# A change to a kernel

A Trainium2 kernel in raw Bass. Each change is traced through the code before it is run; then its result is given, and at the end why.

## The inputs

From the reference program:

~~~python
D_MODEL = 1024
BATCH = 1
SEQ = 512
DEPTH = 1
N_META = 16
BLOCK = 128
N_PAD = BLOCK - N_META
EPS = 1e-6
N_BRANCH = 4
SB_DIM = 64
SB_HEADS = D_MODEL // 128
SB_W = SB_HEADS * SB_DIM
RET_QK = 64
RET_V = 128
RET_HEADS = D_MODEL // 256
RET_QK_W = RET_HEADS * RET_QK
RET_V_W = RET_HEADS * RET_V
RW_DIM = 64
RW_HEADS = D_MODEL // 128
RW_W = RW_HEADS * RW_DIM
RW_W_LORA = 64
RW_A_LORA = 64
RW_V_LORA = 32
RW_G_LORA = 128
RW_IN = 3 * RW_W + RW_W_LORA + RW_A_LORA + RW_G_LORA
RW_LN_EPS = 64e-5
SW_DIM = 64
SW_QH = D_MODEL // 128
SW_KVH = SW_QH // 4
SW_G = SW_QH // SW_KVH
SW_Q_W = SW_QH * SW_DIM
SW_KV_W = SW_KVH * SW_DIM
WINDOW = 128
D_FF = 4 * D_MODEL
IN_SIZES = (SB_W, SB_W, SB_W,
            RET_QK_W, RET_QK_W, RET_V_W, RET_V_W,
            RW_IN,
            SW_Q_W, SW_KV_W, SW_KV_W,
            N_BRANCH * D_MODEL)
N_IN = 3 * SB_W + 2 * RET_QK_W + 2 * RET_V_W + RW_IN + SW_Q_W + 2 * SW_KV_W + N_BRANCH * D_MODEL
def setup_inputs(seed: int = 0) -> dict:
    key = jax.random.key(seed)
    keys = list(jax.random.split(key, 40))
    f32 = jnp.float32
    D = D_MODEL
    def nrm(shape, scale):
        return jax.random.normal(keys.pop(), shape, f32) * scale
    def gain(shape):
        return 1.0 + nrm(shape, 0.05)
    return {
        'x': nrm((BATCH, SEQ, D), 1.0),
        'meta': nrm((N_META, D), 1.0),
        'norm1_g': gain((DEPTH, D)),
        'w_in': nrm((DEPTH, D, N_IN), D ** -0.5),
        'rw_mu': jax.random.uniform(keys.pop(), (DEPTH, RW_IN), f32),
        'rw_w0': jax.random.uniform(keys.pop(), (DEPTH, RW_W), f32, -6.0, -1.0),
        'rw_w2': nrm((DEPTH, RW_W_LORA, RW_W), 0.5 * RW_W_LORA ** -0.5),
        'rw_a0': nrm((DEPTH, RW_W), 0.5),
        'rw_a2': nrm((DEPTH, RW_A_LORA, RW_W), 0.5 * RW_A_LORA ** -0.5),
        'rw_g2': nrm((DEPTH, RW_G_LORA, RW_W), RW_G_LORA ** -0.5),
        'rw_kk': 1.0 + nrm((DEPTH, RW_W), 0.1),
        'rw_ka': 1.0 + nrm((DEPTH, RW_W), 0.1),
        'rw_rk': nrm((DEPTH, RW_HEADS, RW_DIM), 0.1),
        'rw_ln_g': gain((DEPTH, RW_W)),
        'rw_ln_b': nrm((DEPTH, RW_W), 0.02),
        'rw_v0': nrm((DEPTH - 1, RW_W), 0.5),
        'rw_v1': nrm((DEPTH - 1, D, RW_V_LORA), D ** -0.5),
        'rw_v2': nrm((DEPTH - 1, RW_V_LORA, RW_W), 0.5 * RW_V_LORA ** -0.5),
        'sw_qn_g': gain((DEPTH, SW_DIM)),
        'sw_kn_g': gain((DEPTH, SW_DIM)),
        'sw_sink': nrm((DEPTH, SW_QH), 0.5),
        'p_sb': nrm((DEPTH, SB_W, D), SB_W ** -0.5),
        'p_ret': nrm((DEPTH, RET_V_W, D), RET_V_W ** -0.5),
        'p_rw': nrm((DEPTH, RW_W, D), RW_W ** -0.5),
        'p_sw': nrm((DEPTH, SW_Q_W, D), SW_Q_W ** -0.5),
        'w_o': nrm((DEPTH, D, D), D ** -0.5),
        'norm2_g': gain((DEPTH, D)),
        'w_up': nrm((DEPTH, D, D_FF), D ** -0.5),
        'w_down': nrm((DEPTH, D_FF, D), 0.5 * D_FF ** -0.5),
    }
def setup_inputs(seed=0):
    import zlib
    import numpy as np
    out = dict(_drawn_inputs(seed))
    spreads = {}
    factors = {'rw_w2': 8.0,
     'rw_kk': 2.827,
     'rw_ln_g': 4.39,
     'rw_ln_b': 8.0,
     'sw_qn_g': 8.0,
     'sw_kn_g': 8.0,
     'sw_sink': 8.0,
     'norm2_g': 2.855}
    for name, (base, spread) in spreads.items():
        noise = np.random.default_rng([zlib.crc32(name.encode()), seed]).standard_normal(out[name].shape)
        drawn = base * np.exp(spread * noise) if base else spread * noise
        out[name] = __import__('jax').numpy.asarray(drawn.astype(out[name].dtype))
    for name, factor in factors.items():
        out[name] = (out[name] * factor).astype(out[name].dtype)
    return out
~~~

## The kernel

This version passes the check below. Parts that the changes do not touch are left out, as marked.

~~~python
from contextlib import ExitStack
import numpy as np
import concourse.bass as bass
from concourse import mybir
ALU = mybir.AluOpType
ACT = mybir.ActivationFunctionType
AX = mybir.AxisListType
F32 = mybir.dt.float32
F32R = mybir.dt.float32r
P = 128
D = 1024
KD = D // P
T = 512
NB = T // P
N_META = 16
MB = 32
L = MB + T
# ... lines 18 to 21 left out
HD = 64
# ... lines 23 to 26 left out
CH = 64
NCHUNK = 1 + T // CH
LEVELS = 6
NEG = -1.0e30
# ... lines 31 to 40 stand in the diff
RET_POST_FILL = [(0, 1), (1, 2), (1, 2), (2, 2)]
SW_FILL = [(2, 2)] * 2 + [(2, 1)] * 4 + [(1, 1)] * 2
SW_END_FILL = 2
RAW_SLOTS = 3
W_SLOTS = 4
UW = KD * P
def proj_jobs(br):
    return [("proj", br, i) for i in range(KD)]
def gate_jobs(br):
    return [("gate", br, i) for i in range(KD)]
def av_jobs(name):
# ... lines 52 to 62 stand in the diff
PHASE_E = proj_jobs(BRANCH_RET) + gate_jobs(BRANCH_SW)
PHASE_O = [("wo", c, b) for c in range(4) for b in range(NB)]
FH = DFF // P // 2
# ... lines 66 to 69 left out
JOBS = (PHASE_C + PHASE_A + PHASE_B + PHASE_D + PHASE_E + proj_jobs(BRANCH_SW) + PHASE_O + up_jobs(0) +
        down_jobs(0) + up_jobs(1) + down_jobs(1))
JOB_NO = {j: n for n, j in enumerate(JOBS)}
def units_of(job):
# ... lines 74 to 85 stand in the diff
        return [("p", a, b // 2)]
    if kind == "wo":
        return [("w_o", 2 * a), ("w_o", 2 * a + 1)]
    if kind == "up":
        return [("w_up", a * FH + b)]
    c, kk = b
    return [("w_down", a * FH // 2 + kk, c)]
UNITS, UNIT_NO, LAST_JOB = [], {}, {}
for _n, _j in enumerate(JOBS):
    for _u in units_of(_j):
        if _u not in UNIT_NO:
            UNIT_NO[_u] = len(UNITS)
            UNITS.append(_u)
        LAST_JOB[UNIT_NO[_u]] = _n
NU = len(UNITS)
KIND_NO, _c = [], {}
# ... lines 102 to 112 stand in the diff
    for n, u in enumerate(UNITS):
        if u[0] == "p":
            m = ps[u[1]][0][:, 256 * u[2]:256 * u[2] + 256]
        elif u[0] == "w_down":
            m = w_down[0][256 * u[1]:256 * u[1] + 256, 512 * u[2]:512 * u[2] + 512]
        else:
            m = {"w_in": w_in, "w_o": w_o, "w_up": w_up}[u[0]][0][:, P * u[1]:P * u[1] + P]
# ... lines 120 to 167 left out
def build(nc, x, meta, weights, lora, consts, params, gain, out):
    with ExitStack() as ctx:
# ... lines 170 to 189 left out
        h_hi = place("h_hi", [P, KD, L], F32R)
        x_lo = place("x_lo", [P, KD, T], F32R, at=[cursor[0]])
        h_lo = place("h_lo", [P, KD, L], F32R)
        raw = place("raw", [P, RAW_SLOTS, UW])
        w_hi = place("w_hi", [P, W_SLOTS, UW], F32R)
        w_lo = place("w_lo", [P, W_SLOTS, UW], F32R)
# ... lines 196 to 276 left out
        rvm = place("ret_vm", [MB, T], at=at)
# ... lines 278 to 288 left out
        rv = place("ret_v", [P, NB, T], at=at)
# ... lines 290 to 295 left out
        dvmd = place("sw_vmd", [P, 2, 4, HD], at=at)
# ... lines 297 to 299 left out
        dq = place("sw_q", [P, 4, T], at=at)
        dk = place("sw_k", [P, L], at=at)
        dv = place("sw_v", [P, NB, P], at=at)
        assert at[0] <= ret_in_at
        dk2 = place("sw_k2", [P, 2, L], at=[ret_in_at])
        table_at = SBUF_BASE + 4 * CONST_AT["rw_mask"][0]
        assert [k for k in CONSTS][3:6] == ["rw_mask", "levels", "scan_keep"] and \
            CONST_AT["suffix"][0] - CONST_AT["rw_mask"][0] >= 2 * L
        dsq = place("sw_sq", [P, 2, L], at=[table_at])
        assert at[0] <= top
# ... lines 310 to 316 left out
        h2n = place("h2n", [P, NB, D], at=at)
        pst = ctx.enter_context(nc.psum_tensor("pst", [P, 8, 512], F32))
# ... lines 319 to 328 stand in the diff
        swap_in = [sem(f"swap_in{i}") for i in range(2)]
        xb_in = [sem(f"xb_in{b}") for b in range(NB)]
# ... lines 331 to 334 left out
        dense_done = sem("dense_done")
# ... lines 336 to 368 left out
        spill_out = [sem("spill_out0"), sem("spill_out1")]
        gates_in, ret_qk_in, sw_in = sem("gates_in"), sem("ret_qk_in"), sem("sw_in")
        ret_g_in, ret_v_in = sem("ret_g_in"), sem("ret_v_in")
# ... lines 372 to 417 left out
        def h_parts(b):
            if b == NB:
                return [(pst[:, 1, 0:KD * MB].rearrange("p (k c) -> p k c", k=KD), (slice(0, KD), slice(0, MB)), 3)]
            cols, n = slice(MB + P * b, MB + P * b + P), [1, 4, 6, 8][b]
            return [(pst[:, h_bank(b, i), :].rearrange("p (k c) -> p k c", k=4), (slice(4 * i, 4 * i + 4), cols), n + i)
                    for i in range(2)]
        def job_slot(n):
            return n % 2
# ... lines 426 to 588 left out
        def _(pool):
# ... lines 590 to 592 left out
            def low(upto_unit):
                while done[0] < min(upto_unit, NU):
                    u = done[0]
                    pool.wait_ge(hi_ready, u + 1)
                    nc.gpsimd.tensor_tensor(w_lo[:, u % W_SLOTS, :], raw[:, u % RAW_SLOTS, :],
                                            w_hi[:, u % W_SLOTS, :].bitcast(F32), ALU.subtract).then_inc(lo_ready, 1)
                    done[0] += 1
# ... lines 600 to 603 left out
            def sb_values():
                pool.wait_ge(pool_step, 1)
                pool.wait_ge(*emptied(JOB_NO[("av", 1, 0)]))
# ... lines 607 to 609 left out
            def keep_later(v, blocks):
                return nc.gpsimd.affine_select(out=v, in_=v, compare_op=ALU.is_gt, fill=0.0, base=0,
# ... lines 612 to 623 left out
            def sw_values():
                pool.wait_ge(yl_ready, 12)
                pool.wait_ge(zeros_ready, 4)
                nc.gpsimd.memset(dvmd[:], 0.0).then_inc(pool_step, 1)
# ... lines 628 to 634 stand in the diff
                nc.gpsimd.memset(rsz[:], 0.0).then_inc(zeros_ready, 1)
            piece = [FIRST_PIECE[len(PHASE_C)]]
            def pieces(k):
# ... lines 638 to 644 stand in the diff
                pieces(FIRST_PIECE.get(n + k, len(PIECES)) - FIRST_PIECE[n])
            low(UNIT_NO[units_of(PHASE_C[-1])[0]] + W_SLOTS)
            pool.wait_ge(rw_elem, 4)
            pool.wait_ge(table_in, 32)
            pieces(sum(RW_PREP_FILL))
# ... lines 650 to 660 left out
                        ALU.mult).then_inc(m_ready[g], 1)
            for b in range(NB + 1):
# ... lines 663 to 669 stand in the diff
                    pieces(fill["c1"][l] + fill["tu"][l])
                pieces(fill["f"] + fill["wz"] + fill["mn"] + fill["end"])
            pieces(sum(RW_NORM_FILL))
# ... lines 673 to 675 left out
            low(NU)
        @block.scalar
        def _(act):
# ... lines 679 to 684 left out
            def high(upto_unit):
                while units[0] < min(upto_unit, NU):
                    u = units[0]
                    act.wait_ge(raw_in[u % RAW_SLOTS], 16 * (u // RAW_SLOTS + 1))
                    if u >= W_SLOTS:
                        act.wait_ge(dense_done, LAST_JOB[u - W_SLOTS] + 1)
                    nc.scalar.activation(w_hi[:, u % W_SLOTS, :], raw[:, u % RAW_SLOTS, :], ACT.Copy)\
# ... lines 692 to 698 stand in the diff
            def token_scale(b):
                r, src = (P, xt[:, b, :]) if b < NB else (MB, xm[:])
# ... lines 701 to 704 left out
            def token_high(b):
                for src, dst, n in h_parts(b):
                    act.wait_ge(ht_done, n + 1)
                    A(h_hi[:, dst[0], dst[1]], src, ACT.Copy).then_inc(hhi_ready, 1)
# ... lines 709 to 711 left out
            high(1)
# ... lines 713 to 717 left out
            high(2)
            token_high(2)
            token_high(3)
            high(RAW_SLOTS)
            nc.scalar.preload_act_table_set("exp_and_others")
            act.wait_ge(par_ready, 4)
            def c_copy(i):
                n = JOB_NO[PHASE_C[i]]
                act.wait_ge(dense_done, n + 1)
                if i >= 3:
                    act.wait_ge(c_mixed, i - 2)
                A(halves(cbuf[:, i % 3, 1:L + 1]), pair(job_slot(n)), ACT.Copy).then_inc(c_copied, 1)
                after_job(n)
            def rw_prep(t):
# ... lines 732 to 748 left out
                if t == 3:
                    pieces(RW_PREP_FILL[0])
# ... lines 751 to 756 left out
            def pieces(k):
                for _ in range(k):
                    n, part, parts = PIECES[piece[0]]
                    if part == parts - 1:
                        job(n)
                    piece[0] += 1
            def jobs(k):
                n = PIECES[piece[0]][0]
                pieces(FIRST_PIECE.get(n + k, len(PIECES)) - FIRST_PIECE[n])
            def spill_job(n):
                kind, a, b = JOBS[n]
                i, s = SPILL_NO[n], job_slot(n)
                one, buf = pst[:, 2 * s, :], stage[:, i % 2, :]
                if i >= 2:
                    act.wait_ge(spill_out[i % 2], 16 * (i // 2))
                func, scale, rows, to = ACT.Copy, 1.0, P, spill[kind]
                if kind == "bk" or kind == "dk":
                    src, n_ = pair(s), L
                    buf_in = halves(buf)
                    dst = to[:, a, :] if kind == "bk" else to
                else:
# ... lines 778 to 790 stand in the diff
                A(buf_in, src, func, scale=scale).then_inc(spill_copied, 1)
                after_job(n)
                act.wait_ge(spill_copied, i + 1)
                act.dma_start(dst, buf[0:rows, 0:n_]).then_inc(spill_out[i % 2], 16)
# ... lines 795 to 801 stand in the diff
                swap_halves(1)
            def reload_late():
# ... lines 804 to 814 stand in the diff
                one, two = pst[:, 2 * s, :], pair(s)
                if kind in ("aq", "ak", "gate", "up") + SPILLED:
                    act.wait_ge(dense_done, n + 1)
                if kind in SPILLED:
                    spill_job(n)
                    return
                if kind == "aq":
                    A(sb_q[:, a, :], one, ACT.Copy, scale=float(HD) ** -0.5).then_inc(job_out[kind], 1)
                elif kind == "ak":
                    A(halves(sb_k[:, a, :]), two, ACT.Copy).then_inc(job_out[kind], 1)
                elif kind == "gate":
# ... lines 826 to 834 left out
                elif kind == "up":
# ... lines 836 to 840 left out
                    if a == 1 and b == 0:
                        act.wait_ge(dense_done, n)
# ... lines 843 to 857 left out
            def swap_halves(t):
                for to, at_ in ((slice(0, HD), slice(HD, P)), (slice(HD, P), slice(0, HD))):
                    act.dma_start(sb_kx[t % 2][to, :].rearrange("p (a b) -> p a b", a=2),
                                  sb_k[at_, t, MB:].rearrange("p (a b) -> p a b", a=2)[:, :, P:2 * P]).then_inc(swap_in[t % 2], 16)
                    act.dma_start(sb_qx[to, t % 2, :], sb_q[at_, t, P:T]).then_inc(swap_in[t % 2], 16)
# ... lines 863 to 892 left out
            def sb_end(grp):
                for t in (2 * grp, 2 * grp + 1):
                    act.wait_ge(o_done, t + 1)
                    if t == 0:
                        assert PIECES[piece[0]][0] >= y_free(BRANCH_SB)
                        act.wait_ge(dense_done, y_free(BRANCH_SB))
# ... lines 899 to 914 left out
            def ret_norm(h):
# ... lines 916 to 919 left out
                if h == 0:
                    assert PIECES[piece[0]][0] >= y_free(BRANCH_RET)
                    act.wait_ge(dense_done, y_free(BRANCH_RET))
                A(y_hi[:, h, :], ro[:, h, :], ACT.Copy).then_inc(yh_ready, 1)
            def sw_square(i):
                n, src = (T, dq[:, i - 1, :]) if i else (L, dk[:])
                if i == 0:
                    act.wait_ge(sw_in, 48)
# ... lines 928 to 939 left out
            def sw_keys():
                act.wait_ge(dn_ready, 1)
                act.wait_ge(ro_done, NB)
                for kv in range(2):
                    own, other = slice(HD * kv, HD * kv + HD), slice(HD - HD * kv, P - HD * kv)
                    act.dma_start(dk2[other, kv, :], dk[own, :]).then_inc(dk2_in, 16)
# ... lines 946 to 960 left out
            def sw_out(i):
                b, kv = i // 2, i % 2
                act.wait_ge(do_done, i + 1)
                o = pst[:, 6, P:3 * P].rearrange("p (t q) -> p t q", t=2)
                if i < YSW_STEPS:
                    A(ysw[:, 2 * kv:2 * kv + 2, P * b:P * b + P], o, ACT.Copy).then_inc(ysw_ready, 1)
                    return
                if i == YSW_STEPS:
                    assert PIECES[piece[0]][0] >= y_free(BRANCH_SW)
                    act.wait_ge(dense_done, y_free(BRANCH_SW))
                A(y_hi[:, 2 * kv:2 * kv + 2, P * b:P * b + P], o, ACT.Copy).then_inc(yh_ready, 1)
# ... lines 972 to 979 left out
            def merge_tile(k):
                if k == 0:
                    act.wait_ge(dense_done, JOB_NO[("gate", BRANCH_SW, KD - 1)] + 1)
                act.wait_ge(job_out["proj"], 3 * KD + k + 1)
                A(x_hi[:, k, :], merged[:, k, :], ACT.Copy, scale=0.5).then_inc(m_hi, 1)
            def norm2(b):
                if b == 0:
                    act.wait_ge(m_lo, KD)
# ... lines 988 to 991 left out
            def norm2_turn(b):
                for k in range(KD):
# ... lines 994 to 1007 left out
            pieces(RW_PREP_FILL[1])
            for b, (n, c0) in enumerate(rw_blocks):
                m = chunks_of(b)[0][2]
                act.wait_ge(tok_done, 4 * b + 1)
                A(FK[0:n, :, 0, :], pst[0:n, 4, :].rearrange("p (h d) -> p h d", h=RWH), ACT.Copy).then_inc(tok_act, 1)
# ... lines 1013 to 1019 stand in the diff
                        for to, at_, hs, bank in by_parity(b, g):
                            last = A(C1[to, hs, 0:m], two(pst[at_, bank, 0:128])[:, :, 0:m], ACT.Copy)
                        last.then_inc(c1_copied[g], 1)
                    pieces(fill["c1"][l] + fill["tu"][l])
                act.wait_ge(f_done, 2 * b + 1)
                for to, at_, hs, bank in by_parity(b, 0):
                    last = A(FK[to, hs, 1, :], two(pst[at_, bank, 0:128]), ACT.Copy)
                last.then_inc(f_copied[0], 1)
                act.wait_ge(wz_done, 2 * b + 2)
                for to, at_, hs, bank in by_parity(b, 1):
                    last = A(FK[to, hs, :, :], pst[at_, bank, 256:512].rearrange("p (h a d) -> p h a d", h=2, a=2),
                             ACT.Copy)
                last.then_inc(wz_ready[1], 1)
                pieces(fill["f"] + fill["wz"] + fill["mn"] + fill["end"])
                if b == 0:
                    continue
                for ci, (_, col, _) in enumerate(chunks_of(b)):
# ... lines 1037 to 1063 left out
        def _(dve):
# ... lines 1065 to 1141 left out
            def pieces(k):
                for _ in range(k):
                    n, part, parts = PIECES[piece[0]]
                    if part == parts - 1:
                        job(n)
                    piece[0] += 1
# ... lines 1148 to 1150 left out
            def job(n):
# ... lines 1152 to 1154 left out
                if kind in ("av", "proj", "wo"):
                    dve.wait_ge(dense_done, n + 1)
                if kind == "av":
                    cols = slice(2 * P * a, 2 * P * a + 2 * P)
                    if b == 0:
                        dve.wait_ge(yl_ready, 4)
                        V.tensor_copy(sb_vm[:, cols], pst[0:MB, 2 * s, 0:2 * P]).then_inc(job_out[kind], 1)
                    else:
                        V.tensor_copy(sb_v[:, b - 1, cols], pst[:, 2 * s, 0:2 * P]).then_inc(job_out[kind], 1)
# ... lines 1164 to 1175 left out
                elif kind == "wo":
                    dve.wait_ge(x2_in, 16)
                    dst = x2[:, b, 2 * P * a:2 * P * a + 2 * P]
                    V.tensor_tensor(dst, pst[:, 2 * s, 0:2 * P], dst, ALU.add).then_inc(job_out[kind], 1)
# ... lines 1180 to 1186 left out
                elif kind == "down":
                    c, kk = b
                    if kk == FH // 2 - 1:
                        dve.wait_ge(dense_done, n + 1)
                        for blk in range(NB):
                            dst = x2[:, blk, T * c:T * c + T]
                            V.tensor_tensor(dst, pst[:, down_bank(c, blk), :], dst, ALU.add)\
                                .then_inc(job_out["down"], 1)
            def sb_keys():
                dve.wait_ge(zeros_ready, 3)
                dve.wait_ge(*all_out("ak", ("ak", 3, 0)))
# ... lines 1198 to 1229 left out
            def sb_end(grp):
                for t in (2 * grp, 2 * grp + 1):
                    dve.wait_ge(yh_ready, y_count(BRANCH_SB) + t + 1)
# ... lines 1233 to 1239 stand in the diff
                                    C("ret_qdec", P * t, P * t + P).unsqueeze(1).broadcast_to([P, NB, P]),
                                    ALU.mult).then_inc(rqd_ready, 1)
                dve.wait_ge(tanh_done, 3)
                V.scalar_tensor_tensor(out=rg[:], in0=rth[:], scalar=1.0, in1=rg[:], op0=ALU.add, op1=ALU.mult)
            def ret_scores(b):
                n = P if b else MB
                dve.wait_ge(rkt_done, b + 1)
                V.tensor_tensor(rkd[0:n], pst[0:n, 4, 0:2 * P].rearrange("p (h d) -> p h d", h=RETH),
                                C("ret_kdec" if b else "ret_kdec_meta", rows=n).unsqueeze(2).broadcast_to([n, RETH, HD]),
# ... lines 1249 to 1255 left out
            def ret_out(b):
                if b < NB:
# ... lines 1258 to 1262 left out
                    for h in range(RETH):
                        r = slice(HD * (h % 2), HD * (h % 2) + HD)
# ... lines 1265 to 1282 left out
            def sw_keys():
                dve.wait_ge(dn_ready, 1)
                dve.wait_ge(ro_done, NB)
                for kv in range(2):
                    own = slice(HD * kv, HD * kv + HD)
                    V.tensor_copy(dk2[own, kv, :], dk[own, :]).then_inc(keys_copied, 1)
            def sw_scores(i):
                b, kv = i // 2, i % 2
# ... lines 1291 to 1326 left out
            def sw_out(i):
                b, kv = i // 2, i % 2
                if i < YSW_STEPS:
                    return
                ts, cols = slice(2 * kv, 2 * kv + 2), slice(P * b, P * b + P)
# ... lines 1332 to 1346 left out
            def norm2_low(b):
                for k in range(KD):
                    if k % 4 == 0:
                        dve.wait_ge(h2hi_ready, KD * b + k + 4)
# ... lines 1351 to 1434 left out
            for t in range(4):
# ... lines 1436 to 1444 left out
                dve.wait_ge(post_done, 3 * t + 3)
                V.tensor_tensor(y, y, pst[:, 6, :], ALU.mult).then_inc(yf_ready, 1)
# ... lines 1447 to 1453 stand in the diff
                ret_scores=ret_scores, ret_out=ret_out, ret_norm=ret_norm, sw_norm=sw_norm, sw_keys=sw_keys,
                sw_scores=sw_scores, sw_probs=sw_probs, sw_turn=sw_turn, sw_out=sw_out,
                merge_tile=merge_tile, norm2=norm2, norm2_low=norm2_low))
        @block.tensor
        def _(pe):
            M = nc.tensor.matmul
            def wslice(tile, u, k):
                return tile[:, u % W_SLOTS, P * k:P * k + P]
            def product3(out, terms, first=True, final=True):
                for i, ((lh, ll), (rh, rl)) in enumerate(terms):
                    M(out, lh, rh, start=(first and i == 0), stop=False)
                    M(out, lh, rl, start=False, stop=False)
                    last = M(out, ll, rh, start=False, stop=(final and i == len(terms) - 1))
                return last
            def up_product(s, u, k, toks):
                return product3(pst[:, 2 * s, toks], [((wslice(w_hi, u, k), wslice(w_lo, u, k)),
                                                       (x_hi[:, k, toks], x_lo[:, k, toks]))], k == 0, k == KD - 1)
            def job_begin(n, emptied_before=True):
                s = job_slot(n)
                if n >= 2 and emptied_before:
                    pe.wait_ge(*emptied(n - 2))
                pe.wait_ge(lo_ready, UNIT_NO[units_of(JOBS[n])[-1]] + 1)
                return s
            def feature_job(job, cols, part=0, parts=1):
                n = JOB_NO[job]
# ... lines 1479 to 1487 stand in the diff
                        last = product3(pst[:, 2 * s + i, 0:c1 - c0],
                                        [((wslice(w_hi, u, k), wslice(w_lo, u, k)),
                                          (h_hi[:, k, c0:c1], h_lo[:, k, c0:c1]))], k == 0, k == KD - 1)
                if part == parts - 1:
                    last.then_inc(dense_done, 1)
# ... lines 1493 to 1498 left out
            def token_turn(b):
                pe.wait_ge(hn_ready, TOKEN_ORDER.index(b) + 1)
                for k in range(KD):
# ... lines 1502 to 1507 left out
                    if k == KD - 1 or k == 3 and b < NB:
# ... lines 1509 to 1546 left out
            def pieces(k):
                for _ in range(k):
                    n, part, parts = PIECES[piece[0]]
                    job(n, part, parts)
                    piece[0] += 1
            def jobs(k):
                n = PIECES[piece[0]][0]
                pieces(FIRST_PIECE.get(n + k, len(PIECES)) - FIRST_PIECE[n])
            def job(n, part, parts):
                kind, a, b = JOBS[n]
                u = UNIT_NO[units_of(JOBS[n])[0]]
                if kind in ("aq", "bq", "bg", "dq", "gate", "rgate"):
# ... lines 1559 to 1576 stand in the diff
                    us = u % W_SLOTS
                    ws = [slice(2 * P * k + P * (b % 2), 2 * P * k + P * (b % 2) + P) for k in range(4)]
                    product3(pst[:, 2 * s, :], [((w_hi[:, us, ws[k]], w_lo[:, us, ws[k]]), (y_hi[:, k, :], y_lo[:, k, :]))
                                                for k in range(4)]).then_inc(dense_done, 1)
                elif kind == "wo":
                    s = job_begin(n)
                    us = u % W_SLOTS
                    toks = slice(P * b, P * b + P)
                    for k in range(KD):
                        if a == b == 0:
                            pe.wait_ge(m_lo, k + 1)
                        last = product3(pst[:, 2 * s, 0:2 * P].rearrange("p (a f) -> p a f", a=2),
                                        [((x_hi[:, k, toks], x_lo[:, k, toks]),
                                          (w_hi[:, us:us + 2, P * k:P * k + P], w_lo[:, us:us + 2, P * k:P * k + P]))],
                                        k == 0, k == KD - 1)
                    last.then_inc(dense_done, 1)
                elif kind == "up":
                    if a == 1 and b < 2:
                        pe.wait_ge(job_out["down"], 4)
                        s = job_begin(n, emptied_before=False)
                    elif a == 0 and b < 2:
                        s = job_slot(n)
                    else:
                        s = job_begin(n)
                    toks = slice(T // 2 if a == 0 and b < 2 else 0, T)
                    for k in range(KD):
                        if a == b == 0:
                            pe.wait_ge(h2lo_ready, KD * (NB - 1) + k + 1)
                        last = up_product(s, u, k, toks)
                    last.then_inc(dense_done, 1)
                elif kind == "down":
# ... lines 1608 to 1612 left out
                    us = u % W_SLOTS
                    for j in range(2):
                        f = 2 * kk + j
                        ws = slice(T * j, T * j + T)
                        for blk in range(NB):
# ... lines 1618 to 1620 left out
                            toks = slice(P * blk, P * blk + P)
# ... lines 1622 to 1624 left out
                    last.then_inc(dense_done, 1)
# ... lines 1626 to 1696 left out
            def sb_o(h):
# ... lines 1698 to 1703 left out
                if h == 1:
                    pe.wait_ge(*all_out("av", ("av", 1, NB)))
# ... lines 1706 to 1718 left out
                        last.then_inc(o_done, 1)
            def ret_scores(b):
# ... lines 1721 to 1727 stand in the diff
                for t in range(2):
                    last = nc.tensor.transpose(pst[0:n, 4, P * t:P * t + P], rk[:, t, toks], ident)
                last.then_inc(rkt_done, 1)
                if b:
                    if b > 1:
                        pe.wait_ge(rsc_ready, 2 * (b - 1))
                    for h in range(RETH):
                        r = slice(HD * (h % 2), HD * (h % 2) + HD)
                        last = M(pst[:, 5 + h % 2, P * (h // 2):P * (h // 2) + P], rk[r, h // 2, toks],
                                 rq[r, h // 2, P * (b - 1):P * b], start=True, stop=True)
                    last.then_inc(rs_done, 1)
            def ret_out(b):
                n, c0 = rw_blocks[b]
# ... lines 1741 to 1747 stand in the diff
                                 rkd[0:n, h, :], vv[:, P * h:P * h + P], start=True, stop=True)
                    last.then_inc(rkv_done, 1)
                if b:
# ... lines 1751 to 1755 left out
                    for h in range(RETH):
                        o = pst[:, 7 if b % 2 else 1, P * h:P * h + P]
                        M(o, rv[:, b - 1, P * h:P * h + P], rsc[:, h, :], start=True, stop=False)
# ... lines 1759 to 1773 left out
            def sw_scores(i):
                b, kv = i // 2, i % 2
# ... lines 1776 to 1812 left out
            def sw_out(i):
                b, kv = i // 2, i % 2
                pe.wait_ge(dpt_act, i + 1)
                pe.wait_ge(dpt_dve, i + 1)
                if i == 0:
                    pe.wait_ge(sw_in, 48)
# ... lines 1819 to 1835 left out
            def up_early(i):
                n = JOB_NO[("up", 0, i)]
                s = job_begin(n)
                pe.wait_ge(h2lo_ready, 2 * KD)
                for k in range(KD):
                    up_product(s, UNIT_NO[units_of(JOBS[n])[0]], k, slice(0, T // 2))
            def norm2_turn(b):
                pe.wait_ge(h2n_ready, b + 1)
                if b >= 2:
                    pe.wait_ge(h2lo_ready, KD * (b - 1))
                for k in range(KD):
# ... lines 1847 to 1849 left out
            pieces(RW_PREP_FILL[0])
            kksum(3)
            pieces(RW_PREP_FILL[1])
            def places(b, g):
                return [(rows, out_rows_of(b, h)[ci], h) for t in (2 * g, 2 * g + 1)
                        for ci, (rows, _, _) in enumerate(chunks_of(b)) for h in (2 * t, 2 * t + 1)]
            pe.wait_ge(rw_elem, 4)
            for b, (n, c0) in enumerate(rw_blocks):
                toks = slice(c0, c0 + n)
                chunks = chunks_of(b)
                m = chunks[0][2]
                for q, tile in enumerate((lambda t: KR[:, t, 0, toks], lambda t: RV[:, t, toks],
                                          lambda t: KH[:, t, toks], lambda t: BH[:, t, toks])):
# ... lines 1863 to 1866 left out
                        pe.wait_ge(yy_copied, 2 * (b - 1))
                    for t in range(4):
# ... lines 1869 to 1874 stand in the diff
                    for ab, keys in ((0, KH), (1, BH)):
                        for t in (2 * g, 2 * g + 1):
                            for par_ in range(2):
                                r = slice(HD * par_, HD * par_ + HD)
                                o = 256 * (t % 2) + 128 * ab
                                for rows, col, _ in chunks:
                                    last = M(pst[rows, 4 + 2 * g + par_, o:o + 128]
# ... lines 1882 to 1885 left out
                    if g == 0:
                        pieces(fill["score"])
                for l in range(levels_of[b]):
                    step = level0[b] + l
                    for g in range(2 if l else 0):
                        pe.wait_ge(m_ready[g], step + 1)
                        pe.wait_ge(x_ready[g], step)
                        for rows, out_rows, h in places(b, g):
                            o = CH * (h % 4 // 2)
                            last = M(pst[out_rows, 4 + 2 * g + h % 2, o:o + m], MM[rows, step % 2, h, 0:m],
                                     TT[rows, h, 0:m], start=True, stop=True)
                        last.then_inc(c1_done[g], 1)
                    pieces(fill["c1"][l])
                    for g in range(2 if l else 0):
                        pe.wait_ge(c1_copied[g], step - b)
                        for rows, out_rows, h in places(b, g):
# ... lines 1902 to 1948 left out
                for ci, (_, col, _) in enumerate(chunks):
# ... lines 1950 to 1958 left out
                    if ci == 0:
                        for t in range(4):
                            for own in range(2):
                                for cj, (rows, _, _) in enumerate(chunks):
                                    for par_ in range(2):
                                        h = 2 * t + par_
                                        dst = pst[HD * par_:HD * par_ + HD, 6 + cj, CH * t:CH * t + CH]
# ... lines 1966 to 1999 left out
def host_layout(inp):
# ... lines 2001 to 2003 left out
    cols = []
# ... lines 2005 to 2026 left out
~~~

## The check

Each version is built for the chip and then run in the instruction-level simulator with its race detector on. The run must end, and the outputs must be finite and agree with the reference within bounds. A version can fail by a data race, a semaphore race, a deadlock, NaN or inf, wrong values, a read of memory that it has not written, or a refusal by the build. The simulator fills memory that was never written with NaN and refuses most reads of bytes that still belong to an earlier tile. The race detector takes semaphore waits and drains, with what follows from them, as order. Queue order serves between TensorE's matmuls and transposes, except in the row-tile case below; on another engine it does not order a compute instruction's write after an earlier compute instruction's read, whatever the distance. It also counts as data races, when nothing orders them, two engines on one PSUM bank and 32-partition quadrant, reads included; two matmuls from different row tiles of one tiling mode into one bank and quadrant; and two Pool instructions in which different Q7 cores both read or both write the same 16 partitions, the cores being counted from each operand's start partition. A wait on an engine's compute instruction covers its earlier compute instructions. Most reads of SBUF or PSUM bytes last written under another tensor's name are refused, padding included.

## Change 1, to the kernel above

~~~diff
--- before.py
+++ after.py
@@ -31,10 +31,10 @@
 AQ, AK, AV, BQ, BK, BV, BG, CIN, DQ, DK, DV, GZ = 0, 4, 8, 12, 14, 16, 20, 24, 38, 42, 43, 44
 CR, CK, CV, CWA, CG = 0, 4, 8, 12, 13
 BRANCH_SB, BRANCH_RET, BRANCH_RW, BRANCH_SW = 0, 1, 2, 3
-RW_FILL = [dict(score=1, c1=[1, 1, 1, 1, 1], tu=[0, 1, 1, 1, 1], f=0, wz=0, mn=0, end=0)] + \
-          [dict(score=1, c1=[1] * 6, tu=[0, 1, 1, 1, 1, 1], f=0, wz=0, mn=0, end=1)] * NB
-RW_PREP_FILL = [2, 4]
-RW_NORM_FILL = [1, 1, 1, 2]
+RW_FILL = [dict(tok=1, score=2, c1=[1, 1, 1, 1, 1], tu=[0, 1, 1, 2, 2], f=1, wz=1, mn=1, end=2)] + \
+          [dict(tok=1, score=2, c1=[1, 1, 1, 1, 1, 1], tu=[0, 2, 2, 2, 2, 2], f=1, wz=1, mn=1, end=3)] * NB
+RW_PREP_FILL = [4, 8]
+RW_NORM_FILL = [2, 2, 2, 4]
 SB_FILL = [(2, 0)] * 7 + [(2, 2)]
 SB_E = 3
 RET_FILL = [(2, 1)] * 5
@@ -52,11 +52,12 @@
     return [(name, pair, blk) for pair in range(2) for blk in range(NB + 1)]
 PHASE_C = [("c", i, 0) for i in (CWA, CG)] + [("c", i, 0) for i in (CK, CR, CV)] + \
           [("c", i + t, 0) for t in range(1, 4) for i in (CK, CR, CV)]
-SPILLED = ("rgate", "bq", "bk", "bv", "bg", "dq", "dk", "dv")
+SPILLED = ("rgate", "bq", "bk", "bv", "bg", "dq", "dk", "bdv")
 PHASE_A = [("bq", t, 0) for t in range(2)] + [("bk", t, 0) for t in range(2)] + \
-          [("rgate", BRANCH_RW, i) for i in range(KD)] + av_jobs("bv") + \
+          [("rgate", BRANCH_RW, i) for i in range(KD)] + \
+          [("bv", 0, b) for b in range(NB + 1)] + [("bdv", 0, b) for b in range(NB + 1)] + \
           [("bg", t, 0) for t in range(4)] + \
-          [("dq", t, 0) for t in range(4)] + [("dk", 0, 0)] + [("dv", 0, b) for b in range(NB + 1)] + \
+          [("dq", t, 0) for t in range(4)] + [("dk", 0, 0)] + \
           [("ak", t, 0) for t in range(4)] + [("aq", t, 0) for t in range(4)]
 PHASE_B = av_jobs("av") + proj_jobs(BRANCH_RW) + gate_jobs(BRANCH_SB)
 PHASE_D = proj_jobs(BRANCH_SB) + gate_jobs(BRANCH_RET)
@@ -74,12 +75,14 @@
     kind, a, b = job
     if kind == "c":
         return [("w_in", CIN + a)]
-    if kind in ("aq", "ak", "bq", "bk", "bg", "dq", "dk", "dv"):
-        base = {"aq": AQ, "ak": AK, "bq": BQ, "bk": BK, "bg": BG, "dq": DQ, "dk": DK, "dv": DV}[kind]
+    if kind in ("aq", "ak", "bq", "bk", "bg", "dq", "dk"):
+        base = {"aq": AQ, "ak": AK, "bq": BQ, "bk": BK, "bg": BG, "dq": DQ, "dk": DK}[kind]
         return [("w_in", base + a)]
     if kind in ("av", "bv"):
         base = {"av": AV, "bv": BV}[kind]
         return [("w_in", base + 2 * a), ("w_in", base + 2 * a + 1)]
+    if kind == "bdv":
+        return [("w_in", BV + 2), ("w_in", BV + 3), ("w_in", DV)]
     if kind in ("gate", "rgate"):
         return [("w_in", GZ + KD * a + b)]
     if kind == "proj":
@@ -102,11 +105,16 @@
 for _j in JOBS:
     KIND_NO.append(_c.get(_j[0], 0))
     _c[_j[0]] = KIND_NO[-1] + 1
-PIECES = [(n, i, k) for n, j in enumerate(JOBS) for k in [2 if j[0] in ("aq", "ak", "bq", "bk", "bg", "dq", "dk", "gate", "rgate") else 1]
-          for i in range(k)]
+PARTS = {**dict.fromkeys(("aq", "ak", "bq", "bk", "bg", "dq", "dk", "rgate"), 4), "bv": 2, "bdv": 3, "gate": 2}
+PIECES = [(n, i, PARTS.get(j[0], 1)) for n, j in enumerate(JOBS) for i in range(PARTS.get(j[0], 1))]
 FIRST_PIECE = {n: i for i, (n, part, _) in enumerate(PIECES) if part == 0}
 SPILL_NO = {n: i for i, n in enumerate(n for n, j in enumerate(JOBS) if j[0] in SPILLED)}
 assert all(UNIT_NO[units_of(j)[0]] % 2 == 0 for j in JOBS if j[0] in ("av", "bv", "wo"))
+assert UNIT_NO[("w_in", BV + 2)] % W_SLOTS + 3 <= W_SLOTS
+def converted_after(n):
+    us = units_of(JOBS[n])
+    three_free = len(us) == 3 and n == LAST_JOB[UNIT_NO[us[0]]]
+    return UNIT_NO[us[-1 if three_free else 0]] + W_SLOTS
 def pack_weights(w_in, p_sb, p_ret, p_rw, p_sw, w_o, w_up, w_down):
     ps = (p_sb, p_ret, p_rw, p_sw)
     out = np.empty((NU, P, UW), np.float32)
@@ -319,10 +327,10 @@
         def scratch(name, shape):
             return nc.dram_tensor("wait_" + name, shape, F32).ap()
         spill = {"rgate": scratch("gate", (P, KD, T)), "bq": scratch("ret_q", (P, 2, T)),
-                 "bk": scratch("ret_k", (P, 2, L)), "bv": scratch("ret_v", (P, NB, T)),
-                 "bvm": scratch("ret_vm", (MB, T)), "bg": scratch("ret_g", (P, 4, T)),
+                 "bk": scratch("ret_k", (P, 2, L)), "bv": scratch("ret_v", (P, NB, 2 * P)),
+                 "bvm": scratch("ret_vm", (MB, 2 * P)), "bg": scratch("ret_g", (P, 4, T)),
                  "dq": scratch("sw_q", (P, 4, T)), "dk": scratch("sw_k", (P, L)),
-                 "dv": scratch("sw_v", (P, NB, P)), "dvm": scratch("sw_vm", (MB, P))}
+                 "bdv": scratch("ret_sw_v", (P, NB, 3 * P)), "bdvm": scratch("ret_sw_vm", (MB, 3 * P))}
         def sem(name):
             return ctx.enter_context(nc.semaphore(name))
         const_in, table_in = sem("const_in"), sem("table_in")
@@ -628,7 +636,7 @@
                 pool.wait_ge(pool_step, 2)
                 for kv in range(2):
                     for j in range(4):
-                        pool.dma_start(dvmd[MB * j:MB * j + MB, kv, j, :], spill["dvm"][:, HD * kv:HD * kv + HD])\
+                        pool.dma_start(dvmd[MB * j:MB * j + MB, kv, j, :], spill["bdvm"][:, 2 * P + HD * kv:2 * P + HD * kv + HD])\
                             .then_inc(sw_vmd_ready, 16)
             def ret_prep():
                 pool.wait_ge(yl_ready, 8)
@@ -638,7 +646,7 @@
                 for _ in range(k):
                     n, part, parts = PIECES[piece[0]]
                     if part == parts - 1:
-                        low(UNIT_NO[units_of(JOBS[n])[0]] + W_SLOTS)
+                        low(converted_after(n))
                     piece[0] += 1
             def jobs(k):
                 n = PIECES[piece[0]][0]
@@ -663,7 +671,7 @@
                 fill = RW_FILL[b]
                 level_mask(b, 0)
                 level_mask(b, 1)
-                pieces(fill["score"])
+                pieces(fill["tok"] + fill["score"])
                 for l in range(levels_of[b]):
                     if 1 <= l < levels_of[b] - 1:
                         level_mask(b, l + 1)
@@ -692,7 +700,7 @@
                         .then_inc(hi_ready, 1)
                     units[0] += 1
             def after_job(n):
-                high(UNIT_NO[units_of(JOBS[n])[0]] + W_SLOTS)
+                high(converted_after(n))
             A = nc.scalar.activation
             act.dma_start(gain_row[:], gain).then_inc(gain_in, 16)
             nc.scalar.preload_act_table_set("natural_log_exp_and_others")
@@ -778,13 +786,12 @@
                     n_ = T
                     if kind == "rgate":
                         func, scale, dst = ACT.Tanh, 0.5, to[:, b, :]
-                    elif kind in ("bv", "dv"):
-                        n_ = 2 * P if kind == "bv" else P
-                        cols = slice(n_ * a, n_ * a + n_)
+                    elif kind in ("bv", "bdv"):
+                        n_ = 2 * P if kind == "bv" else 3 * P
                         if b:
-                            dst = to[:, b - 1, cols]
+                            dst = to[:, b - 1, :]
                         else:
-                            rows, dst = MB, spill[kind + "m"][:, cols]
+                            rows, dst = MB, spill[kind + "m"]
                     else:
                         dst = to[:, a, :]
                     src, buf_in = one[0:rows, 0:n_], buf[0:rows, 0:n_]
@@ -795,7 +802,7 @@
             def reload_early():
                 act.wait_ge(yl_ready, 4)
                 for i in range(2):
-                    act.wait_ge(spill_out[i], 16 * (len(SPILL_NO) // 2))
+                    act.wait_ge(spill_out[i], 16 * ((len(SPILL_NO) + 1 - i) // 2))
                 act.dma_start(gate_t[:], spill["rgate"]).then_inc(gates_in, 16)
                 act.wait_ge(*all_out("aq", ("aq", 3, 0)))
                 swap_halves(0)
@@ -804,11 +811,13 @@
                 act.wait_ge(yl_ready, 8)
                 act.dma_start(rk[:], spill["bk"]).then_inc(ret_qk_in, 16)
                 act.dma_start(rq[:], spill["bq"]).then_inc(ret_qk_in, 16)
-                act.dma_start(rvm[:], spill["bvm"]).then_inc(ret_qk_in, 16)
+                act.dma_start(rvm[:, 0:2 * P], spill["bvm"]).then_inc(ret_qk_in, 16)
+                act.dma_start(rvm[:, 2 * P:], spill["bdvm"][:, 0:2 * P]).then_inc(ret_qk_in, 16)
                 act.dma_start(rg[:], spill["bg"]).then_inc(ret_g_in, 16)
-                act.dma_start(rv[:], spill["bv"]).then_inc(ret_v_in, 16)
-                for tile, name in ((dq, "dq"), (dk, "dk"), (dv, "dv")):
-                    act.dma_start(tile[:], spill[name]).then_inc(sw_in, 16)
+                act.dma_start(rv[:, :, 0:2 * P], spill["bv"]).then_inc(ret_v_in, 16)
+                act.dma_start(rv[:, :, 2 * P:], spill["bdv"][:, :, 0:2 * P]).then_inc(ret_v_in, 16)
+                for tile, kept in ((dq, spill["dq"]), (dk, spill["dk"]), (dv, spill["bdv"][:, :, 2 * P:])):
+                    act.dma_start(tile[:], kept).then_inc(sw_in, 16)
             def job(n):
                 kind, a, b = JOBS[n]
                 s = job_slot(n)
@@ -1013,7 +1022,7 @@
                 act.wait_ge(tok_done, 4 * b + 2)
                 A(VT[0:n, :], pst[0:n, 5, :], ACT.Copy).then_inc(tok_act, 1)
                 fill = RW_FILL[b]
-                pieces(fill["score"])
+                pieces(fill["tok"] + fill["score"])
                 for l in range(levels_of[b]):
                     for g in range(2 if l else 0):
                         act.wait_ge(c1_done[g], level0[b] - b + l)
@@ -1233,7 +1242,7 @@
                     V.tensor_tensor(y_lo[:, t, :], pst[:, 1 + 2 * (t % 2), :], y_hi[:, t, :].bitcast(F32),
                                     ALU.subtract).then_inc(yl_ready, 1)
             def ret_gate():
-                dve.wait_ge(ret_qk_in, 48)
+                dve.wait_ge(ret_qk_in, 64)
                 for t in range(2):
                     V.tensor_tensor(rqd[:, t, :].rearrange("p (b i) -> p b i", b=NB),
                                     rq[:, t, :].rearrange("p (b i) -> p b i", b=NB),
@@ -1447,7 +1456,7 @@
                 dve.wait_ge(yh_ready, t + 1)
                 if t == 0:
                     for i in range(2):
-                        dve.wait_ge(spill_out[i], 16 * (len(SPILL_NO) // 2))
+                        dve.wait_ge(spill_out[i], 16 * ((len(SPILL_NO) + 1 - i) // 2))
                 V.tensor_tensor(y_lo[:, t, :], y, y_hi[:, t, :].bitcast(F32), ALU.subtract).then_inc(yl_ready, 1)
             run_after_rw(pieces, jobs, dict(
                 sb_keys=sb_keys, sb_meta=sb_meta, sb_soft=sb_soft, sb_sums=sb_sums, sb_end=sb_end, ret_gate=ret_gate,
@@ -1479,9 +1488,10 @@
                 s = job_begin(n) if part == 0 else job_slot(n)
                 u = UNIT_NO[units_of(job)[0]]
                 for i, (c0, c1) in enumerate(cols):
-                    if len(cols) == parts == 2 and i != part:
+                    p, of = (part, parts) if len(cols) == 1 else (part - parts // 2 * i, max(parts // 2, 1))
+                    if not 0 <= p < of:
                         continue
-                    ks = range(KD) if len(cols) == 2 else range(KD * part // parts, KD * (part + 1) // parts)
+                    ks = range(KD * p // of, KD * (p + 1) // of)
                     for k in ks:
                         if n == 0:
                             pe.wait_ge(hlo_ready, 4 + 4 * i + k // 4)
@@ -1559,18 +1569,18 @@
                     feature_job(JOBS[n], [(MB, L)], part, parts)
                 elif kind in ("ak", "bk", "dk"):
                     feature_job(JOBS[n], ALL, part, parts)
-                elif kind in ("av", "bv", "dv"):
-                    s = job_begin(n)
+                elif kind in ("av", "bv", "bdv"):
+                    s = job_begin(n) if part == 0 else job_slot(n)
                     r, toks = (P, slice(MB + P * (b - 1), MB + P * b)) if b else (MB, slice(0, MB))
                     us = u % W_SLOTS
-                    if kind == "dv":
-                        o = pst[0:r, 2 * s, 0:P]
-                        wsl = lambda w, k: wslice(w, u, k)
-                    else:
-                        o = pst[0:r, 2 * s, 0:2 * P].rearrange("p (a f) -> p a f", a=2)
-                        wsl = lambda w, k: w[:, us:us + 2, P * k:P * k + P]
-                    product3(o, [((h_hi[:, k, toks], h_lo[:, k, toks]), (wsl(w_hi, k), wsl(w_lo, k)))
-                                 for k in range(KD)]).then_inc(dense_done, 1)
+                    nu = len(units_of(JOBS[n]))
+                    o = pst[0:r, 2 * s, 0:P * nu].rearrange("p (a f) -> p a f", a=nu)
+                    wsl = lambda w, k: w[:, us:us + nu, P * k:P * k + P]
+                    last = product3(o, [((h_hi[:, k, toks], h_lo[:, k, toks]), (wsl(w_hi, k), wsl(w_lo, k)))
+                                        for k in range(KD * part // parts, KD * (part + 1) // parts)],
+                                    part == 0, part == parts - 1)
+                    if part == parts - 1:
+                        last.then_inc(dense_done, 1)
                 elif kind == "proj":
                     s = job_begin(n)
                     pe.wait_ge(yl_ready, y_count(a) + 4)
@@ -1721,7 +1731,7 @@
                 n, c0 = rw_blocks[b]
                 toks = slice(c0, c0 + n)
                 if b == 0:
-                    pe.wait_ge(ret_qk_in, 48)
+                    pe.wait_ge(ret_qk_in, 64)
                     pe.wait_ge(yl_ready, y_count(BRANCH_RET))
                 else:
                     pe.wait_ge(rstate, 4 * b)
@@ -1741,7 +1751,7 @@
                 if b < NB:
                     pe.wait_ge(rkd_ready, b + 1)
                     if b == 0:
-                        pe.wait_ge(ret_v_in, 16)
+                        pe.wait_ge(ret_v_in, 32)
                     vv = rv[:, b - 1, :] if b else rvm[:]
                     for h in range(RETH):
                         last = M(pst[HD * (h % 2):HD * (h % 2) + HD, 4, 2 * P + P * (h // 2):3 * P + P * (h // 2)],
@@ -1869,6 +1879,7 @@
                         last = nc.tensor.transpose(pst[0:n, 4 + q, P * t:P * t + P], tile(t), ident)
                     last.then_inc(tok_done, 1)
                 fill = RW_FILL[b]
+                pieces(fill["tok"])
                 pe.wait_ge(tok_act, 2 * b + 2)
                 pe.wait_ge(tok_dve, 2 * b + 2)
                 for g in range(2):
~~~

### Trace

1. The hunks in order.
 - Fill tables: RW_FILL gains `tok` and larger counts; RW_PREP_FILL and RW_NORM_FILL double.
 - PHASE_A: `bv` keeps only pair 0; `bdv` joins BV+2, BV+3 and DV in five jobs; `dv` goes.
 - `units_of`: a three-unit job.
 - PARTS/PIECES: 4, 3 or 2 parts; a slot assert; new `converted_after`.
 - DRAM scratch: `bv` (P, NB, 256), `bdv` (P, NB, 384), with meta rows `bvm`, `bdvm`.
 - Pool: `dvmd` loads from `bdvm`; `low(converted_after(n))`; `tok` in the fill.
 - Act: `high(converted_after(n))`; spill widths; `spill_out` counts; reloads into `rvm`, `rv`, `dv`; `tok` fill.
 - DVE: `ret_qk_in` 64, `spill_out` counts.
 - PE: split feature jobs, split `bv`/`bdv` jobs, waits 64 and 32, a `pieces(fill["tok"])` after the token transposes.

2. Fill totals against PHASE_A. New pieces: bq 2*4=8, bk 8, rgate 32, bv 5*2=10, bdv 5*3=15, bg 16, dq 16, dk 4, ak 16, aq 16; sum 141. Fill: prep 12; block 0 is 1+2+5+6+1+1+1+2=19; each later block is 1+2+6+10+1+1+1+3=25, four make 100; norm 10. Sum 141. The old pair also agrees, 73 against 73. DVE takes no job of these kinds, so its missing `tok` need not matter here; its loop lines are left out.

3. Unit numbers. PHASE_C has 5+9=14 distinct units, 0..13. Then bq 14,15; bk 16,17; rgate 18..25; bv 26,27; bdv 28,29,30; bg 31..34; dq 35..38; dk 39; ak 40..43; aq 44..47; av 48..51. The assert gives 28 % 4 + 3 = 3 <= 4, and the two-unit bases 26 and 48 are even. The slice `us:us + nu` with us=0, nu=3 covers slots 0..2, which hold 28, 29, 30. The layout is sound.

4. Feature job split. For `ak`-like jobs with parts=4 and two column ranges: part 0 gives i=0 p=0 of 2, i=1 p=-2 skipped; part 1 gives p=1; parts 2 and 3 give i=1 p=0 and 1. k runs 0..3 then 4..7, so each range starts at k=0 and stops at k=7. For the `c` calls with parts=1: `max(parts // 2, 1)` is 1, p=0 for both ranges, all k. One-range jobs with 4 parts take two k each. Every part executes a product, so `last` exists.

5. Who converts the weights that `bdv` block 0 needs? PE's `job_begin` waits `lo_ready, UNIT_NO[units_of(JOBS[n])[-1]] + 1`, which is 30+1 = 31. Pool's subtract for unit 30 waits `hi_ready, u + 1` = 31. Act raises `hi_ready` in `high(upto_unit)`, whose loop is `while units[0] < min(upto_unit, NU)`, so `high(x)` converts units 0..x-1.
 Act's calls: the last `c` job (unit 13) gives 13+4=17; bq 0 gives 18; the last rgate (unit 25) gives 29.
 Each bv job has us = [26, 27], so `len(us) == 3` is false and `us[0] + W_SLOTS` = 30. After all five bv jobs, units 0..29 are converted and `hi_ready` is 30.

6. Does any later call reach 31 before PE needs it? The next in act's order is the `bdv` block 0 job. Its `converted_after` is 28+4=32 (not the last use, so not three_free), which would convert 30 and 31. But `after_job(n)` stands in `spill_job`, after `act.wait_ge(dense_done, n + 1)` in `job(n)` and after the spill copy. dense_done n+1 comes from PE's `bdv` 0 last part, and PE begins part 0 only once `lo_ready` is 31.
 So PE waits for Pool, Pool for act's unit 30, and act for PE's job.
 In the old sequence the second bv pair needed 29+1=30 and `high(30)` supplied exactly that; the third unit is one past the limit.

7. Could slot timing or a run-ahead engine break the cycle? Even if Pool's own list runs ahead, its `bdv` 0 piece calls `low(32)`, where unit 30 still waits on `hi_ready` 31. The `three_free` branch acts only for `n == LAST_JOB[UNIT_NO[us[0]]]`, the fifth `bdv` job, too late. The early calls `high(1)`, `high(2)`, `high(RAW_SLOTS)` stop at 3. Some act lines are left out, but the printed job path is the one that supplies units one job ahead.

8. Where it strikes. `bdv` 0 owns pieces 58..60 (8+8+32+10 before it). Prep 12 + block 0 19 + block 1 25 = 56, so in block 2 `tok` takes piece 56 and `score` takes 57 and 58. PE stops inside block 2's score fill. Act in block 2 then waits for `c1_done` or for dense_done; either comes from the stopped PE queue.

9. Remaining places. SPILLED jobs number 2+2+8+5+5+4+4+1=31, so `(31+1-i)//2` gives 16 for buffer 0 and 15 for buffer 1, matching the alternating increments. `ret_qk_in`: rk, rq and two rvm halves make 64, waited at 64 by DVE and PE. `ret_v_in`: two halves, 32. `sw_in`: three loads, 48, unchanged. `rvm` and `rv` columns 0..255 and 256..511 are both written. A `bdv` output is 384 fp32 = 1536 bytes, inside the one 2 KiB PSUM bank that the Trainium skill allows a matmul. Its start on k=0 and stop on k=7 suit the accumulation across three parts: k 0..1, 2..4, 5..7.

10. Weighing: counts, layouts and reload waits agree. Unit 30's conversion is placed behind the job that consumes it, on every schedule, since all three queues are fixed. The accesses altered after this point are not reached. The forecast is a hang at the first `bdv` job, with `lo_ready` at 30 and PE waiting for 31.

Verdict before the run: it deadlocks (chance of passing: 4 in 100).

### Result

The version deadlocked.

~~~text
DeadlockException: Deadlock detected!
simulate(): machine quiescent with 58 timeline(s) still parked — deadlock:
  core 0 I-1495: parked on SemWait { wait: SyncWait { sync_type: semaphore, id: 147, ant_name: Some("c1_done0"), wait_mode: sem_ge_imm, wait_value: Some(10), wait_reg: None }, receive_overhead_ns: 8 }
  core 0 I-241: parked on SemWait { wait: SyncWait { sync_type: semaphore, id: 113, ant_name: Some("lo_ready"), wait_mode: sem_ge_imm, wait_value: Some(31), wait_reg: None }, receive_overhead_ns: 0 }
  core 0 I-3335: parked on SemWait { wait: SyncWait { sync_type: semaphore, id: 143, ant_name: Some("am_done"), wait_mode: sem_ge_imm, wait_value: Some(11), wait_reg: None }, receive_overhead_ns: 7 }
[cut]
~~~

## Trying a fix

Steps 5 and 6 found this fault: I-241 waits `lo_ready` 31, unit 30 of the first `bdv`; `c1_done0` 10 is Act's wait in block 2, behind PE. The list is cut. Running `bg` first makes `bdv` units 32 to 34, and the last `bg` supplies `high(35)` and `low(35)`.

~~~diff
--- before.py
+++ after.py
@@ -56,6 +56,6 @@
 PHASE_A = [("bq", t, 0) for t in range(2)] + [("bk", t, 0) for t in range(2)] + \
           [("rgate", BRANCH_RW, i) for i in range(KD)] + \
-          [("bv", 0, b) for b in range(NB + 1)] + [("bdv", 0, b) for b in range(NB + 1)] + \
-          [("bg", t, 0) for t in range(4)] + \
+          [("bv", 0, b) for b in range(NB + 1)] + \
+          [("bg", t, 0) for t in range(4)] + [("bdv", 0, b) for b in range(NB + 1)] + \
           [("dq", t, 0) for t in range(4)] + [("dk", 0, 0)] + \
           [("ak", t, 0) for t in range(4)] + [("aq", t, 0) for t in range(4)]
~~~

Units 28 to 31 become `bg` and 32 to 34 `bdv`, in slots 0 to 2, so the assert holds. The last `bg` ends at piece 73 and supplies `lo_ready` 35 for piece 74, both in block 2's last `tu` fill. Pool should have passed its level masks there, which a start in the score fill would not assure. Piece and spill totals stay. The left-out mask waits and the never-reached reloads are the remaining risk. Chance of passing: 84 in 100.

The patched version passed the check.

The run ends and passes, which fits the cause; the patched version was not run on a chip. The reorder cures the fault: unit 34 is converted on the last `bg`, without `bdv`'s completion, and no wait is added. It gives up only the adjacency of `bv` and `bdv`. That a start in the score fill would be unsafe for Pool's masks is a guess at left-out lines, untested. `converted_after` could assert this supply.

## Why change 1 failed

The rule comes from the code: the conversions finished before a job must reach its last unit, counted without that job's own completion. Before the change no job had more than two units, so `units_of(...)[0] + W_SLOTS` always reached the next pair. A chip would hang too: the Trainium skill's page on debugging hangs names unsatisfiable semaphore waits as a cause.

The trace in hindsight. The forecast was right. Steps 5 and 6 decided it and hold. Step 8's place is confirmed: 12 + 19 + 25 = 56 pieces precede block 2, and Act's parked value belongs to that block. Recounts hold: 141 pieces against 141 fills, 31 spilled jobs giving 16 and 15, and waits of 64, 32 and 48. Step 2's remark on DVE's missing `tok` rests on left-out lines, and so does how far ahead Pool gets in step 7; that `low` waits only for `hi_ready` is printed. The patched version keeps the reloads and split products, so its run clears them under this check. No second fault showed in the patched version's run.

To carry over. When a job in a rotating weight buffer grows to need more units, compute for its first instance the count the consumer waits for and the count of units converted once the earlier jobs have finished; the second must reach the first without the job's own completion.
